# A change to a kernel

A Trainium2 kernel in raw Bass. Each change is traced through the code before it is run; then its result is given, and at the end why.

## The inputs

From the reference program:

~~~python
D_MODEL = 1024
BATCH = 1
SEQ = 512
DEPTH = 2
N_EVEN = (DEPTH + 1) // 2
N_ODD = DEPTH // 2
EPS = 1e-6
ROPE_THETA = 10000.0
BLOCK = 128
A_HEADS = 8
A_KV_HEADS = 2
A_GROUP = A_HEADS // A_KV_HEADS
A_HEAD_DIM = D_MODEL // 16
A_WINDOW = 128
A_WIDTH = A_HEADS * A_HEAD_DIM
A_KV_WIDTH = A_KV_HEADS * A_HEAD_DIM
B_WIDTH = D_MODEL // 2
POOL_WINDOWS = (2, 4, 8, 16)
B_GROUPS = len(POOL_WINDOWS)
B_GROUP_DIM = B_WIDTH // B_GROUPS
EVEN_IN = A_WIDTH + 2 * A_KV_WIDTH + B_WIDTH
C_HEADS = 8
C_NOPE = 64
C_ROPE = 32
C_VDIM = 64
C_Q_RANK = D_MODEL // 4
C_KV_RANK = D_MODEL // 8
C_WIDTH = C_HEADS * C_VDIM
D_WIDTH = D_MODEL // 2
D_BLOCKS = 8
D_BLOCK_DIM = D_WIDTH // D_BLOCKS
CONV_WIDTH = 4
LRU_C = 8.0
ODD_IN = C_Q_RANK + C_KV_RANK + C_ROPE + 2 * D_WIDTH
D_FF = 4 * D_MODEL
F32 = jnp.float32
DEPTH_2 = 1
PLE_DIM = 256
D_MIX = D_MODEL
HEAD_DIM = 64
RMS_EPS = 1e-6
CONV_W = D_MIX // 4
CONV_K = 3
NSA_HEADS = 6
NSA_KV_HEADS = 2
NSA_GROUP = NSA_HEADS // NSA_KV_HEADS
def setup_inputs(seed=0):
    out = dict(first_inputs(seed))
    for name, value in second_inputs(seed + 1).items():
        if name != "x":
            out[name + "_2"] = value
    return out
def setup_inputs(seed=0):
    import zlib
    import numpy as np
    out = dict(_drawn_inputs(seed))
    spreads = {}
    factors = {'e_norm_mix': 4.451,
     'e_sink': 8.0,
     'e_pool_scale': 4.474,
     'o_norm_mix': 3.407,
     'o_g_cq': 8.0,
     'o_g_ckv': 8.0,
     'o_conv_b': 10.306,
     'o_lru_ba': 64.0,
     'o_lru_bx': 64.0,
     'final_norm': 7.958,
     'conv_b_2': 28.294,
     'norm_mlp': 6.632,
     'norm_mix_2': 5.162,
     'cmp_pe_2': 23.27,
     'p_2': 8.0,
     'w_ple_gate_2': 8.0,
     'w_ple_proj_2': 8.0}
    for name, (base, spread) in spreads.items():
        noise = np.random.default_rng([zlib.crc32(name.encode()), seed]).standard_normal(out[name].shape)
        drawn = base * np.exp(spread * noise) if base else spread * noise
        out[name] = __import__('jax').numpy.asarray(drawn.astype(out[name].dtype))
    for name, factor in factors.items():
        out[name] = (out[name] * factor).astype(out[name].dtype)
    return out
~~~

## The kernel

This version passes the check below. Parts that the changes do not touch are left out, as marked.

~~~python
from contextlib import ExitStack
import concourse.bass as bass
import numpy as np
from concourse import mybir
F32 = mybir.dt.float32
F32R = mybir.dt.float32r
ALU = mybir.AluOpType
ACT = mybir.ActivationFunctionType
AX = mybir.AxisListType.X
P = 128
SEQ = 512
D = 1024
KT = D // P
TT = SEQ // P
FF = 4 * D
SUBS = 8
RING = 4
EPS = 1e-6
NEG = -1e30
EVEN_HEADS, EVEN_GROUP = 8, 4
LRU_C = 8.0
MLA_HEADS, NOPE, ROPE = 8, 64, 32
NSA_R, HD = 3, 64
CMP_BLOCK, CMP_STRIDE = 32, 16
# ... lines 25 to 34 stand in the diff
TILE0, SUB0, NTILES = {}, {}, {}
_t = _s = 0
for _name, _n, _k in STAGES:
    TILE0[_name], SUB0[_name], NTILES[_name] = _t, _s, _n
# ... lines 39 to 44 left out
    for name, tiles, k in STAGES:
# ... lines 46 to 72 left out
NORMS = [("even", 8), ("mlp0", 8), ("odd", 8), ("cq", 2), ("ckv", 1), ("mlp1", 8), ("final", 16),
         ("mix2", 0), ("out", 8)]
NORM, SQ0, NORM_TILES = {}, {}, dict(NORMS)
_t = 0
for _i, (_name, _n) in enumerate(NORMS):
    NORM[_name], SQ0[_name] = _i, _t
# ... lines 79 to 86 left out
    at, out = 0, {}
# ... lines 88 to 105 left out
def program(nc, x_t, stream, params, consts, ropes, invcnt, p_t, out_t):
    with ExitStack() as ctx:
        def sb(name, shape, dt=F32):
            return ctx.enter_context(nc.sbuf_tensor(name, shape, dt))
        def sem(name):
            return ctx.enter_context(nc.semaphore(name))
# ... lines 112 to 124 stand in the diff
        con = sb("con", [P, NCONST])
        par = sb("par", [P, NPARAM])
        negm = sb("negm", [P, 96])
        den = sb("den", [P, 96])
        rden = sb("rden", [P, 96])
        gates = sb("gates", [P, TT * 32])
        small = sb("small", [P, 16, 8])
        std = sb("std", [P, len(NORMS), TT])
        rtok = sb("rtok", [P, len(NORMS), TT])
# ... lines 134 to 136 left out
        bank = [ctx.enter_context(nc.psum_tensor(f"bank{i}", [P, SEQ], F32)) for i in range(8)]
        raw_in = [sem(f"raw_in{i}") for i in range(RING)]
        hi_made, lo_made, block_used = sem("hi_made"), sem("lo_made"), sem("block_used")
        acc_full, z_ready = sem("acc_full"), sem("z_ready")
        split_hi, split_lo = sem("split_hi"), sem("split_lo")
        sq_ready, sq_used = sem("sq_ready"), sem("sq_used")
        std_ready, rtok_ready, rms_full, rms_ready = sem("std_ready"), sem("rtok_ready"), sem("rms_full"), sem("rms_ready")
        x_in = [sem(f"x_in{m}") for m in range(KT)]
        par_in, con_in, rope_in, inv_in, p_in = (sem(s) for s in ("par_in", "con_in", "rope_in", "inv_in", "p_in"))
        rot_full, roped = sem("rot_full"), sem("roped")
        turned, v_tok = sem("turned"), sem("v_tok")
        s_full, masked, sink_put, exp_done = sem("s_full"), sem("masked"), sem("sink_put"), sem("exp_done")
        p_ready, pt_full, pt_ready, pv_done = sem("p_ready"), sem("pt_full"), sem("pt_ready"), sem("pv_done")
        o_out = sem("o_out")
# ... lines 151 to 157 stand in the diff
        log_den, lse_ready, lse_full, lse_exp = sem("log_den"), sem("lse_ready"), sem("lse_full"), sem("lse_exp")
        ls_max, ple_sig = sem("ls_max"), sem("ple_sig")
        vstep, y_ready, stored = sem("vstep"), sem("y_ready"), sem("stored")
        def c(name, lo=0, hi=None):
            a, b = CCOL[name]
            return con[:, a + lo:(b if hi is None else a + hi)]
        def g(name, i=0, n=1):
            return par[:, PCOL[name][0] + i:PCOL[name][0] + i + n]
        ident = c("ident")
# ... lines 167 to 170 left out
        z0, z1, z2 = Z(0), Z(1), Z(2)
        splits = {}
        def place(name, op, first, n):
            for i in range(n):
# ... lines 175 to 184 stand in the diff
            return ap.rearrange("p (a r) -> p r a", r=r)
        def residues(ap, r):
            return ap.rearrange("p (r a) -> p r a", r=r)
        def unit(u, family):
            if family == "even":
                lo, hi, b = u["lo"], u["hi"], slice(64 * u["g"], 64 * u["g"] + 64)
                off = P * (lo - u["qt"] + 1)
                return dict(q=z0(u["j"])[b, P * u["qt"]:P * (u["qt"] + 1)], k=z0(4)[b, P * lo:P * hi], n=P * (hi - lo),
                            mask=c("band", off, off + P * (hi - lo)), scale=HD ** -0.5, sink=4 * u["g"] + u["j"],
                            v=[z0(5)[:, P * t + 64 * u["g"]:P * t + 64 * u["g"] + 64] for t in range(lo, hi)],
                            out=(64 * u["g"], P * u["qt"]), gate=None)
# ... lines 196 to 204 stand in the diff
                qt, br = u["qt"], u["branch"]
                n = N_CMP if br == 0 else P * (qt + 1)
                col = 32 * qt + 9 * u["g"] + 3 * u["r"] + br
                return dict(q=z2(8 + u["r"])[b, P * qt:P * (qt + 1)], n=n,
                            k=cmpk[b, 0:N_CMP] if br == 0 else z2(11 + 2 * br)[b, 0:n],
                            mask=c("cmpmask", 32 * qt, 32 * qt + N_CMP) if br == 0 else c("causal", 640 - n, 640),
                            scale=HD ** -0.5, sink=None,
# ... lines 212 to 256 left out
        def _(pe):
            seen = {"split": 0}
            def need_split(name, i):
                n = SPLIT0[name] + i + 1
                if n > seen["split"]:
                    pe.wait_ge(split_lo, n)
                    seen["split"] = n
# ... lines 264 to 283 left out
            def linear(name, operand, n=SEQ, subs=None, after=None, headed=0):
                t0, s, ntiles = TILE0[name], SUB0[name], NTILES[name]
                nsub = {a: k for a, _, k in STAGES}[name]
                count = subs or (lambda i: nsub)
                end = s + sum(count(i) for i in range(ntiles))
                s += SUBS * headed
                for i in range(headed, ntiles):
                    t = t0 + i
                    if t >= 4:
                        pe.wait_ge(z_ready, t - 3)
                    for k in range(count(i)):
                        if s % SUBS == 0:
                            pe.wait_ge(lo_made, s // SUBS + 1)
                        hi, lo = operand(i, k)
                        mm = product(bank[4 + t % 4][:, 0:n], s // SUBS % RING, s % SUBS, hi, lo, k == 0, k == count(i) - 1)
                        s += 1
                        if (s % SUBS == 0 or s == end) and k < count(i) - 1:
                            mm.then_inc(block_used, 1)
                    mm.then_inc(acc_full, 1)
                    if after:
                        after(i)
            def split_operand(name):
                def operand(i, k):
                    need_split(name, k)
                    return splits[name, k]
                return operand
            def norm_sums(name, tiles=None):
                for m in range(NORM_TILES[name]) if tiles is None else tiles:
# ... lines 312 to 318 stand in the diff
                pe.wait_ge(rtok_ready, NORM[name] + 1)
# ... lines 320 to 337 stand in the diff
                    if turn_count[0] >= 2:
                        pe.wait_ge(v_tok, turn_count[0] - 1)
                    for t in range(TT):
# ... lines 341 to 350 stand in the diff
                            pe.wait_ge(masked, gu - 1)
                        pe.matmul(bank[2 + step % 2][:, 0:u["n"]], u["q"], u["k"], start=True, stop=True).then_inc(s_full, 1)
                    i = step - TURN_LAG
                    if 0 <= i < n:
# ... lines 355 to 358 left out
                        for a in range(0, u["n"], P):
                            w = min(P, u["n"] - a)
                            mm = pe.transpose(bank[4 + i % 2][0:w, a:a + P], probs(i, SEQ)[:, a:a + w], ident)
                        mm.then_inc(pt_full, 1)
# ... lines 363 to 380 left out
            def mlp(layer):
# ... lines 382 to 399 left out
                def down(i, j, first, last):
                    pe.wait_ge(lo_made, RING * i + (b1 + j + 1))
                    pe.wait_ge(mlp_lo, RING * i + (layer * FF // P + j + 1))
                    for m in range(KT):
                        if first and m == 4:
                            pe.wait_ge(z_ready, t1)
                        mm = product(bank[m][:, :], (b1 + j) % RING, m, mlp_op[:, 0, j % 2, :], mlp_op[:, 1, j % 2, :], first, last)
                        if last:
                            mm.then_inc(acc_full, 1)
                    if not last:
                        mm.then_inc(block_used, 1)
# ... lines 411 to 414 left out
                        down(i, j, False, False)
                for j in range(RING):
                    down(FF // P // RING - 1, j, False, j == RING - 1)
            pe.wait_ge(con_in, 16)
# ... lines 419 to 425 stand in the diff
            pe.wait_ge(v_tok, 1)
            pe.wait_ge(z_ready, TILE0["eout"])
            attention("even")
            linear("eout", lambda i, k: (need_split("pooled" if k >= 4 else "eattn", k % 4),
                                         splits["pooled" if k >= 4 else "eattn", k % 4])[1],
                   after=behind("mlp0"))
            mlp(0)
            pe.wait_ge(z_ready, TILE0["oin"])
# ... lines 434 to 455 stand in the diff
            mlp(1)
            pe.wait_ge(z_ready, TILE0["zin"])
            head("zin", "mix2", "final")
            norm_spread("final")
            norm_spread("mix2")
            def at_zin(n):
                if n == 8:
                    pe.wait_ge(silu_made, 1)
                    for t in range(TT):
                        mm = pe.transpose(bank[0][:, 32 * t:32 * (t + 1)], z2(17)[0:32, P * t:P * (t + 1)],
                                          ident[0:32, 0:32])
                    mm.then_inc(gates_turned, 1)
# ... lines 468 to 517 left out
        def _(act):
            prepared = [0]
            def prepare(n):
                while prepared[0] <= min(n, NBLOCKS - 1):
                    b = prepared[0]
                    act.wait_ge(raw_in[b % RING], 16 * (b // RING + 1))
                    if b >= RING:
                        what, count = BLOCK_END[b - RING]
                        act.wait_ge(acc_full if what == "tile" else block_used, count)
                    nc.scalar.activation(w_hi[:, b % RING, :], raw[:, b % RING, :], ACT.Copy).then_inc(hi_made, 1)
                    prepared[0] += 1
            def prepare_stage(name):
                i = [s[0] for s in STAGES].index(name)
                end = SUB0[STAGES[i + 1][0]] if i + 1 < len(STAGES) else NBLOCKS * SUBS
                prepare(end // SUBS - 1 + RING - 1)
            def hi_of(name, i, src, scale=1.0):
                nc.scalar.activation(splits[name, i][0], src, ACT.Copy, scale=scale).then_inc(split_hi, 1)
            def square(name, m, src, scale=1.0):
                q = SQ0[name] + m
                if q >= 2:
                    act.wait_ge(sq_used, q - 1)
# ... lines 539 to 545 stand in the diff
                    if stage:
                        prepare(SUB0[stage] // SUBS + m + RING - 1)
                    ready(m)
                    square(name, m, x[:, m, :])
                    if gain:
                        hi_of(name, m, x[:, m, :], g(gain, m))
# ... lines 552 to 561 stand in the diff
                        if u["sink"] is not None:
                            act.wait_ge(sink_put, gu + 1)
                        if step >= 4:
                            act.wait_ge(pt_full, gu - 3)
                        w = u["n"] + (u["sink"] is not None)
                        nc.scalar.activation(probs(step, w), tmp[:, step % 2, 0:w], ACT.Exp,
                                             bias=negm[:, step:step + 1], scale=-1.0,
                                             accum_out=den[:, step:step + 1]).then_inc(exp_done, 1)
                    i = step - TURN_LAG
                    if 0 <= i < n:
                        u, gu = units[i], u0 + i
                        act.wait_ge(pt_full, gu + 1)
                        if i >= 2:
                            act.wait_ge(pv_done, gu - 1)
                        w, m = (u["n"] + P - 1) // P * P, min(P, u["n"])
                        nc.scalar.activation(tmp[0:m, 4 + i % 2, 0:w], bank[4 + i % 2][0:m, 0:w],
                                             ACT.Copy).then_inc(pt_ready, 1)
                    for k in groups_after(family, step):
                        evacuate(k)
# ... lines 581 to 649 left out
            for i in range(4):
                act.wait_ge(z_ready, TILE0["pool"] + i + 1)
                hi_of("pooled", i, z0(10 + i))
            def even_out(k):
                if k == 0:
                    act.wait_ge(acc_full, TILE0["pool"] + 4)
                group_done("even", k)
                hi_of("eattn", k, bank[(GROUP0["even"] + k) % 2][:, :])
            attention("even", even_out)
            act.dma_start(rope[:, :, :], ropes[1]).then_inc(rope_in, 16)
# ... lines 660 to 694 stand in the diff
            prepare_stage("ukn")
            prepare_stage("uv")
# ... lines 697 to 710 stand in the diff
            for m in range(KT):
                act.wait_ge(z_ready, TILE0["down1"] + m + 1)
                square("final", 2 * m, x[:, m, :])
# ... lines 714 to 716 left out
            act.wait_ge(src_ready, 14)
            nc.scalar.activation(std[:, NORM["mix2"], :], small[:, 11, 0:TT], ACT.Sqrt, bias=c("eps"),
                                 scale=1.0 / D).then_inc(std_ready, 1)
# ... lines 720 to 769 left out
        def _(dve):
            steps = [0]
            def mark(ins):
                ins.then_inc(vstep, 1)
                steps[0] += 1
                return steps[0]
            def step(ins):
                dve.wait_ge(vstep, mark(ins))
            TTn, TS, STT = nc.vector.tensor_tensor, nc.vector.tensor_scalar, nc.vector.scalar_tensor_tensor
            def lo_of(name, i, src, scale=None):
                e = SPLIT0[name] + i
                dve.wait_ge(split_hi, e + 1)
                hi, lo = splits[name, i]
                if scale is None:
                    return TTn(lo, src, hi.bitcast(F32), ALU.subtract).then_inc(split_lo, 1)
                return STT(lo, src, scale, hi.bitcast(F32), ALU.mult, ALU.subtract).then_inc(split_lo, 1)
            def spread(name, slot=0, then=None, gain=None):
                k = NORM[name]
                dve.wait_ge(std_ready, k + 1)
                if gain is None:
                    nc.vector.reciprocal(rtok[:, k, :], std[:, k, :]).then_inc(rtok_ready, 1)
                else:
                    step(nc.vector.reciprocal(small[:, 9, 0:TT], std[:, k, :]))
                    TTn(rtok[:, k, :], small[:, 9, 0:TT], gain, ALU.mult).then_inc(rtok_ready, 1)
                if then:
# ... lines 795 to 801 stand in the diff
                    if ready:
                        ready(m)
                    lo_of(name, m, x[:, m, :], g(gain, m))
                spread(name)
            def taken(name, i):
                t = TILE0[name] + i
                dve.wait_ge(acc_full, t + 1)
                return bank[4 + t % 4]
            def scaled(name, i, out, slot=0, m=P):
                src = taken(name, i)
                TTn(out[0:m, :], src[0:m, :], rms[0:m, slot, :], ALU.mult).then_inc(z_ready, 1)
            def residual(name):
# ... lines 814 to 838 stand in the diff
                        inverted = mark(nc.vector.reciprocal(rden[:, i:i + 1], den[:, i:i + 1]))
                    if s < n:
                        u, gu = units[s], u0 + s
                        if s >= 2:
                            dve.wait_ge(exp_done, gu - 1)
                        if u["sink"] is not None:
                            col = small[:, 13, u["sink"]:u["sink"] + 1]
                            nc.vector.tensor_copy(tmp[:, s % 2, u["n"]:u["n"] + 1], col).then_inc(sink_put, 1)
                        dve.wait_ge(s_full, gu + 1)
                        nc.vector.tensor_tensor_reduce(
                            tmp[:, s % 2, 0:u["n"]], bank[2 + s % 2][:, 0:u["n"]], u["mask"], -u["scale"],
                            3e38 if u["sink"] is None else col, ALU.add, ALU.min, negm[:, s:s + 1]).then_inc(masked, 1)
# ... lines 851 to 886 left out
            def cut_conv(out, src, taps, w, bias, done=None):
                at = [i for i, s in enumerate(taps) if s == 0][0]
                step(TS(out, src, w(at), bias, ALU.mult, ALU.add))
                others = [i for i, s in enumerate(taps) if s]
                for i in others:
                    a, b = max(0, -taps[i]), SEQ - max(0, taps[i])
                    ins = STT(out[:, a:b], src[:, a + taps[i]:b + taps[i]], w(i), out[:, a:b], ALU.mult, ALU.add)
                    if done is not None and i == others[-1]:
                        ins.then_inc(done, 1)
                    else:
                        step(ins)
            def log_decay():
# ... lines 899 to 911 left out
                TS(small[:, 14, :], small[:, 9, :], -LRU_C, None, ALU.mult).then_inc(sp_made, 1)
                TS(small[:, 15, :], small[:, 9, :], -LRU_C / 2, None, ALU.mult).then_inc(sp_made, 1)
            dve.wait_ge(par_in, 16)
            TS(small[:, 13, :], g("sink", 0, 8), -1.0, None, ALU.mult)
            norm("even", "g_even", lambda m: dve.wait_ge(x_in[m], 16))
            log_decay()
# ... lines 918 to 924 stand in the diff
            for grp in range(4):
                u = z0(6 + grp)
                dve.wait_ge(z_ready, TILE0["ein"] + 6 + grp + 1)
                if grp:
                    dve.wait_ge(src_ready, grp)
                else:
                    dve.wait_ge(roped, 5)
# ... lines 932 to 946 left out
            for i in range(4):
                src = taken("pool", i)
                TS(z0(10 + i), src[:, :], g("pool_scale", i), None, ALU.mult).then_inc(z_ready, 1)
            for i in range(4):
                lo_of("pooled", i, z0(10 + i))
            def even_out(k):
                src = group_bank("even", k)
                lo_of("eattn", k, src[:, :])
            dve.wait_ge(src_ready, 4)
            attention("even", even_out)
            residual("eout")
# ... lines 958 to 1019 stand in the diff
            mlp(1)
            def second_norm():
                first = rtok[:, NORM["final"], :]
                step(TTn(small[:, 11, 4:8], first, first, ALU.mult))
                TTn(small[:, 11, 0:TT], small[:, 11, 4:8], bank[0][:, TT:2 * TT], ALU.mult).then_inc(src_ready, 1)
# ... lines 1025 to 1028 left out
            def code_positions():
                for i in range(4):
                    kv, half = i // 2, i % 2
# ... lines 1032 to 1137 left out
def sub_blocks(w, cols=None):
    k, _ = w.shape
    if cols is not None:
        wide = np.zeros((k, len(cols)), w.dtype)
        there = np.asarray(cols) >= 0
        wide[:, there] = w[:, np.asarray(cols)[there]]
        w = wide
    m = w.shape[1]
    if m % P:
        w = np.concatenate([w, np.zeros((k, P - m % P), w.dtype)], axis=1)
    return w.reshape(k // P, P, -1, P).transpose(2, 0, 1, 3)
# ... lines 1149 to 1154 left out
def padded(blocks):
    blocks = blocks.reshape(-1, P, P)
    short = -len(blocks) % SUBS
    return np.concatenate([blocks, np.zeros((short, P, P), blocks.dtype)]) if short else blocks
def heads(n_pairs, stride, offset=0, dh=64):
    return [offset + dh * (j + stride * s) + i for j in range(n_pairs) for s in range(2) for i in range(dh)]
def weight_stream(a):
    span = lambda lo, n: list(range(lo, lo + n))
    out = []
    ein = heads(4, 4) + span(512, 768)
    out.append(padded(sub_blocks(a["e_w_in"][0], ein)))
    out.append(padded(a["e_w_pool"][0]))
    rows = heads(4, 4) + span(512, 512)
    out.append(padded(sub_blocks(a["e_w_out"][0][rows])))
    def mlp(layer):
        out.append(padded(sub_blocks(a["w_mlp1"][layer])))
# ... lines 1171 to 1182 stand in the diff
    out.append(padded(sub_blocks(a["o_w_ukv"][0], ukn)))
    uv = [P * h + 64 + i for h in range(MLA_HEADS) for i in range(64)]
    out.append(padded(sub_blocks(a["o_w_ukv"][0], uv)))
    out.append(padded(sub_blocks(a["o_w_out"][0])))
# ... lines 1187 to 1191 left out
    tiles = sub_blocks(a["w_in_2"][0], zin)[ZIN]
# ... lines 1193 to 1199 left out
    gate, proj = sub_blocks(a["w_ple_gate_2"][0]), sub_blocks(a["w_ple_proj_2"][0])
    out.append(padded(np.concatenate([gate, proj], axis=1)))
# ... lines 1202 to 1205 left out
    tiles = lambda v: v.reshape(-1, P).T
    pe = a["cmp_pe_2"][0].transpose(2, 0, 1).reshape(HD, 2 * CMP_BLOCK)
    w2 = pair_diagonal(a["cmp_w2_2"][0])
    bias = np.stack([a["o_lru_ba"][0], a["o_lru_bx"][0]], axis=1)
# ... lines 1210 to 1216 left out
    return np.ascontiguousarray(np.concatenate([parts[n].reshape(P, w) for n, w in PARAM_COLS], axis=1))
# ... lines 1218 to 1226 left out
    rot = np.zeros((2, P, P))
    for first, half, which in ((0, 32, 0), (64, 32, 0), (64, 16, 1)):
# ... lines 1229 to 1237 left out
    return np.concatenate([parts[k].reshape(P, w) for k, w in CONST_COLS], axis=1).astype(np.float32)
# ... lines 1239 to 1241 left out
    for layer, first, half, n in ((0, 0, 32, 4), (1, 64, 16, 2)):
# ... lines 1243 to 1266 left out
~~~

## The check

Each version is built for the chip and then run in the instruction-level simulator with its race detector on. The run must end, and the outputs must be finite and agree with the reference within bounds. A version can fail by a data race, a semaphore race, a deadlock, NaN or inf, wrong values, a read of memory that it has not written, or a refusal by the build. The simulator fills memory that was never written with NaN and refuses most reads of bytes that still belong to an earlier tile.

## Change 1, to the kernel above

~~~diff
--- before.py
+++ after.py
@@ -25,10 +25,12 @@
 N_CMP = (SEQ - CMP_BLOCK) // CMP_STRIDE + 1
 DILATIONS = (1, 4, 16)
 STAGES = [("ein", 10, 8), ("pool", 4, 1), ("eout", 8, 8), ("up0", 32, 8), ("down0", 8, 32),
-          ("oin", 12, 8), ("lru", 16, 1), ("uq", 8, 2), ("ukn", 8, 1), ("uv", 4, 1), ("oout", 8, 8),
+          ("oin", 6, 8), ("lru_a", 8, 1), ("oin_b", 2, 8), ("lru_b", 8, 1), ("oin_c", 4, 8), ("uq", 8, 2), ("ukn", 8, 1), ("uv", 4, 1), ("oout", 8, 8),
           ("up1", 32, 8), ("down1", 8, 32), ("zin", 6, 8),
           *((f"{kind}{i}", n, 8) for i in range(8) for kind, n in (("zin_by", 1), ("cmp", 0))),
           ("zin_rest", 19, 8), ("out2", 8, 8), ("ple", 16, 5)]
+OIN = [4, 5, 6, 7, 8, 9, 10, 11, 0, 1, 2, 3]
+LRU_UNITS = [0, 4, 1, 5, 2, 6, 3, 7]
 ZIN = [11, 12, 13, 14, 16, 17, 27, 28, 29, 15, 2, 4, 3, 5, 0, 1, 6, 7, 18, 19, 20, 30, 31, 32, 8, 9, 10,
        21, 22, 23, 24, 25, 26]
 assert sorted(ZIN) == list(range(33))
@@ -112,13 +114,14 @@
         arena = sb("arena", [P, 49, SEQ])
         base = nc.sbuf_base - 49 * SEQ * 4
         opA = nc.alloc_sbuf_tensor_at("opA", [P, 2, KT, SEQ], F32R, offset=base)
+        op_any = nc.alloc_sbuf_tensor_at("op_any", [P, 49, SEQ], F32R, offset=base)
         opC = nc.alloc_sbuf_tensor_at("opC", [P, 2, KT, SEQ], F32R, offset=base + 33 * SEQ * 4)
         x = sb("x", [P, KT, SEQ])
         raw = sb("raw", [P, RING, D])
         w_hi = sb("w_hi", [P, RING, D], F32R)
         w_lo = sb("w_lo", [P, RING, D], F32R)
         mlp_op = sb("mlp_op", [P, 2, 2, SEQ], F32R)
-        more = nc.alloc_sbuf_tensor_at("more", [P, 2, SEQ], F32, offset=nc.sbuf_base - 4 * SEQ * 4)
+        more = nc.alloc_sbuf_tensor_at("more", [P, 4, SEQ], F32, offset=nc.sbuf_base - 4 * SEQ * 4)
         tmp = sb("tmp", [P, 6, SEQ])
         rms = sb("rms", [P, 3, SEQ])
         rope = sb("rope", [P, 2, SEQ])
@@ -151,7 +154,7 @@
         relu_made, mlp_hi, mlp_lo = sem("relu_made"), sem("mlp_hi"), sem("mlp_lo")
         src_ready = sem("src_ready")
         key_rope = sem("key_rope")
-        gate_sig, decay_made, beta_sq, beta_made, gelu_made = (sem(s) for s in ("gate_sig", "decay_made", "beta_sq", "beta_made", "gelu_made"))
+        decay_made, beta_sq, beta_made, gelu_made = (sem(s) for s in ("decay_made", "beta_sq", "beta_made", "gelu_made"))
         lam_act, sp_made = sem("lam_act"), sem("sp_made")
         silu_made, hid_in, hid_sig, hid_made, cmp_full, cmp_ready = (sem(s) for s in ("silu_made", "hid_in", "hid_sig", "hid_made", "cmp_full", "cmp_ready"))
         gates_turned, gates_ready = sem("gates_turned"), sem("gates_ready")
@@ -175,10 +178,22 @@
                 splits[name, i] = (op[:, 0, first + i, :], op[:, 1, first + i, :])
         for name, op, first, n in (
                 ("even", opC, 0, 8), ("pool", opC, 0, 4), ("pooled", opC, 4, 4), ("eattn", opC, 0, 4),
-                ("mlp0", opA, 0, 8), ("odd", opA, 0, 8), ("xc", opA, 0, 4), ("cq", opA, 4, 2), ("ckv", opA, 6, 1),
-                ("lru", opA, 4, 4), ("mattn", opA, 0, 4), ("mlp1", opC, 0, 8), ("mix2", opC, 0, 8),
+                ("mlp0", opA, 0, 8), ("odd", opA, 0, 8), ("ckv", opA, 6, 1), ("mlp1", opC, 0, 8), ("mix2", opC, 0, 8),
                 ("conv2", opC, 0, 2), ("nsa", opC, 2, 3), ("dil", opC, 5, 3), ("ple", opA, 0, 8)):
             place(name, op, first, n)
+        for i in range(4):
+            splits["xc", i] = splits["cq", i % 2] = (mlp_op[:, 0, i % 2, :], mlp_op[:, 1, i % 2, :])
+            splits["lru", i] = (op_any[:, 16 + 4 + i, :], op_any[:, 16 + 8 + i, :])
+            splits["mattn", i] = (op_any[:, (4, 5, 12, 13)[i], :], op_any[:, 16 + (0, 1, 14, 15)[i], :])
+        mla_q = [arena[:, i, :] for i in (0, 1, 2, 3, 8, 9, 10, 11)]
+        mla_k = [z1(i) for i in (12, 13, 16, 17, 20, 21, 24, 25)]
+        mla_v = [z1(28), z1(29), arena[:, 7, :], arena[:, 15, :]]
+        def decay_tmp(u):
+            return z1(4 + u) if u < 4 else tmp[:, u - 4, :]
+        def gate(kind, u):
+            return 8 * (u // 4) + 4 * kind + u % 4
+        def gate_tile(kind, u):
+            return z1(12 + gate(kind, u))
         opE = nc.alloc_sbuf_tensor_at("opE", [P, 2, 4, SEQ], F32R, offset=base + 18 * SEQ * 4)
         place("cmp", opE, 0, 4)
         def dilate(ap, r):
@@ -196,9 +211,9 @@
             if family == "mla":
                 h, qt = u["h"], u["qt"]
                 at = 64 * (h % 2)
-                return dict(q=z1(12 + h)[0:96, P * qt:P * (qt + 1)], k=z1(20 + h)[0:96, :], n=SEQ,
+                return dict(q=mla_q[h][0:96, P * qt:P * (qt + 1)], k=mla_k[h][0:96, :], n=SEQ,
                             mask=c("causal", 0, SEQ), scale=(NOPE + ROPE) ** -0.5, sink=None,
-                            v=[z1(28 + h // 2)[:, P * t + at:P * t + at + 64] for t in range(TT)],
+                            v=[mla_v[h // 2][:, P * t + at:P * t + at + 64] for t in range(TT)],
                             out=(at, P * qt), gate=None)
             b = slice(64 * u["g"], 64 * u["g"] + 64)
             if "r" in u:
@@ -312,7 +327,7 @@
                     pe.wait_ge(sq_ready, SQ0[name] + m + 1)
                     for t in range(TT):
                         col = t + (TT * (m % 2) if name == "final" else 0)
-                        mm = pe.matmul(bank[0][:, col:col + 1], tmp[:, 4 + (SQ0[name] + m) % 2, P * t:P * (t + 1)], c("ones"),
+                        mm = pe.matmul(bank[2 if name == "ckv" else 0][:, col:col + 1], tmp[:, 4 + (SQ0[name] + m) % 2, P * t:P * (t + 1)], c("ones"),
                                        start=(m == 0 and t == 0), stop=(m == NORM_TILES[name] - 1), skip_group_check=True)
                     mm.then_inc(sq_used, 1)
             def norm_spread(name):
@@ -320,18 +335,17 @@
                 if name == "mix2":
                     pe.wait_ge(rms_ready, NORM[name])
                 for t in range(TT):
-                    mm = pe.matmul(bank[1][:, P * t:P * (t + 1)], rtok[:, NORM[name], t:t + 1].broadcast_to([P, P]), ident,
+                    mm = pe.matmul(bank[3 if name == "ckv" else 1][:, P * t:P * (t + 1)], rtok[:, NORM[name], t:t + 1].broadcast_to([P, P]), ident,
                                    start=True, stop=True)
                 mm.then_inc(rms_full, 1)
             def behind(name):
                 return lambda i: norm_sums(name, [i - 2]) if i >= 2 else None
             turn_count = [0]
-            def rotate(first, tiles, rot, m):
-                for i, (tile, ready) in enumerate(tiles):
-                    pe.wait_ge(z_ready, ready)
-                    if i >= 2:
-                        pe.wait_ge(roped, first + i - 1)
-                    pe.matmul(bank[2 + i % 2][0:m, :], rot[0:m, 0:m], tile[0:m, :], start=True, stop=True).then_inc(rot_full, 1)
+            def rotate(n, tile, ready, rot, m, b):
+                pe.wait_ge(z_ready, ready)
+                if n >= 2:
+                    pe.wait_ge(roped, n - 1)
+                pe.matmul(bank[b][0:m, :], rot[0:m, 0:m], tile[0:m, :], start=True, stop=True).then_inc(rot_full, 1)
             def turn_values(tiles):
                 for tile, ready in tiles:
                     pe.wait_ge(z_ready, ready)
@@ -341,10 +355,11 @@
                         mm = pe.transpose(bank[turn_count[0] % 2][:, P * t:P * (t + 1)], tile[:, P * t:P * (t + 1)], ident)
                     mm.then_inc(turned, 1)
                     turn_count[0] += 1
-            def attention(family):
+            def attention(family, beside=lambda step: None):
                 units, u0 = FAMILY[family], UNIT0[family]
                 n = len(units)
                 for step in range(n + VALUE_LAG):
+                    beside(step)
                     if step < n:
                         u, gu = units[step], u0 + step
                         if step >= 2:
@@ -419,7 +434,8 @@
             head("ein", "even", "even")
             norm_spread("even")
             linear("ein", split_operand("even"), headed=HEAD)
-            rotate(0, [(z0(i), TILE0["ein"] + i + 1) for i in range(5)], c("rot_even"), P)
+            for i in range(5):
+                rotate(i, z0(i), TILE0["ein"] + i + 1, c("rot_even"), P, 2 + i % 2)
             turn_values([(z0(5), TILE0["ein"] + 6)])
             linear("pool", lambda i, k: (need_split("pool", i), splits["pool", i])[1])
             pe.wait_ge(roped, 5)
@@ -434,22 +450,33 @@
             head("oin", "odd", "odd")
             norm_spread("odd")
             linear("oin", split_operand("odd"), headed=HEAD)
-            linear("lru", lambda i, k: (need_split("xc", i % 4), splits["xc", i % 4])[1])
-            norm_sums("cq")
-            norm_spread("cq")
+            for part, at in (("a", 0), ("b", 2)):
+                linear(f"lru_{part}", lambda i, k: (need_split("xc", at + i // 4), splits["xc", at + i // 4])[1])
+                if part == "a":
+                    linear("oin_b", split_operand("odd"))
+            linear("oin_c", split_operand("odd"), after=lambda i: norm_sums("cq", [i - 2]) if i >= 2 else None)
             norm_sums("ckv")
-            norm_spread("ckv")
-            linear("uq", split_operand("cq"))
+            def spread_ranks(i):
+                if i == 2:
+                    norm_spread("cq")
+                    norm_spread("ckv")
+                    rotate(5, z1(3), TILE0["oin_c"] + 4, c("rot_mla"), 96, 2)
+            linear("uq", split_operand("cq"), after=spread_ranks)
+            for h in range(2):
+                rotate(6 + h, mla_q[h], TILE0["uq"] + h + 1, c("rot_mla"), 96, 3 - h)
             linear("ukn", split_operand("ckv"))
             linear("uv", split_operand("ckv"))
-            rotate(5, [(z1(3), TILE0["oin"] + 4)] + [(z1(12 + h), TILE0["uq"] + h + 1) for h in range(MLA_HEADS)],
-                   c("rot_mla"), 96)
-            turn_values([(z1(28 + i), TILE0["uv"] + i + 1) for i in range(4)])
-            pe.wait_ge(roped, 14)
-            pe.wait_ge(key_rope, MLA_HEADS)
+            turn_values([(mla_v[i], TILE0["uv"] + i + 1) for i in range(4)])
             pe.wait_ge(v_tok, 5)
             pe.wait_ge(z_ready, TILE0["oout"])
-            attention("mla")
+            def beside_mla(step):
+                h = step // 4 + 2
+                if step % 4 == 1 and h < MLA_HEADS:
+                    rotate(6 + h, mla_q[h], TILE0["uq"] + h + 1, c("rot_mla"), 96, 6 + h % 2)
+                if step % 4 == 0 and step // 4 < MLA_HEADS:
+                    pe.wait_ge(roped, 7 + step // 4)
+                    pe.wait_ge(key_rope, step // 4 + 1)
+            attention("mla", beside_mla)
             linear("oout", lambda i, k: (need_split("lru" if k >= 4 else "mattn", k % 4),
                                          splits["lru" if k >= 4 else "mattn", k % 4])[1],
                    after=behind("mlp1"))
@@ -539,7 +566,7 @@
                 nc.scalar.activation(tmp[:, 4 + q % 2, :], src, ACT.Square, scale=scale).then_inc(sq_ready, 1)
             def root(name, n):
                 act.wait_ge(sq_used, SQ0[name] + NORM_TILES[name])
-                nc.scalar.activation(std[:, NORM[name], :], bank[0][:, 0:TT], ACT.Sqrt, bias=c("eps"),
+                nc.scalar.activation(std[:, NORM[name], :], bank[2 if name == "ckv" else 0][:, 0:TT], ACT.Sqrt, bias=c("eps"),
                                      scale=1.0 / n).then_inc(std_ready, 1)
             def norm(name, gain, ready, stage=None):
                 for m in range(KT):
@@ -552,10 +579,11 @@
                 root(name, D)
             def rows(stage):
                 return lambda m: act.wait_ge(z_ready, TILE0[stage] + m + 1)
-            def attention(family, evacuate):
+            def attention(family, evacuate, beside=lambda step: None):
                 units, u0 = FAMILY[family], UNIT0[family]
                 n = len(units)
                 for step in range(n + VALUE_LAG + 1):
+                    beside(step)
                     if step < n:
                         u, gu = units[step], u0 + step
                         act.wait_ge(masked, gu + 1)
@@ -660,35 +688,62 @@
             norm("mlp0", "g_mlp0", rows("eout"), "eout")
             mlp(0)
             norm("odd", "g_odd", rows("down0"))
-            prepare_stage("oin")
-            for i in range(4):
-                act.wait_ge(src_ready, 4 + i + 1)
-                act.wait_ge(acc_full, TILE0["oin"] + 12)
-                hi_of("xc", i, z1(28 + i))
-            prepare_stage("lru")
-            for i in range(16):
-                act.wait_ge(z_ready, TILE0["lru"] + i + 1)
-                nc.scalar.activation(z1(12 + i), z1(12 + i), ACT.Sigmoid).then_inc(gate_sig, 1)
+            b = SUB0["oin"] // SUBS
+            half = len(LRU_UNITS) // 2
+            def xc_hi(part):
+                for i in (2 * part, 2 * part + 1):
+                    act.wait_ge(src_ready, 4 + i + 1)
+                    if part:
+                        act.wait_ge(acc_full, TILE0["oin_b"])
+                    hi_of("xc", i, z1(28 + i))
+            def gates_of(part):
+                t0 = TILE0["lru_b" if part else "lru_a"]
+                act.wait_ge(z_ready, t0)
+                for i in range(2 * half):
+                    act.wait_ge(acc_full, t0 + i + 1)
+                    u, kind = LRU_UNITS[half * part + i // 2], i % 2
+                    nc.scalar.activation(gate_tile(kind, u), bank[4 + (t0 + i) % 4][:, :], ACT.Sigmoid,
+                                         bias=g("gate_b", gate(kind, u))).then_inc(z_ready, 1)
+            def decays_of(part):
+                for i in range(half):
+                    u = LRU_UNITS[half * part + i]
+                    act.wait_ge(z_ready, TILE0["lru_b" if part else "lru_a"] + 2 * half)
+                    nc.scalar.activation(decay_tmp(u), gate_tile(0, u), ACT.Exp,
+                                         scale=small[:, 14, u:u + 1]).then_inc(decay_made, 1)
+                    nc.scalar.activation(gate_tile(0, u), gate_tile(0, u), ACT.Tanh,
+                                         scale=small[:, 15, u:u + 1]).then_inc(decay_made, 1)
+                    if i == 1:
+                        prepare(b + (14 if part else 11))
+            def betas_of(part):
+                for i in range(half * part, half * (part + 1)):
+                    act.wait_ge(beta_sq, i + 1)
+                    u = LRU_UNITS[i]
+                    nc.scalar.activation(decay_tmp(u), decay_tmp(u), ACT.Sqrt, scale=-1.0).then_inc(beta_made, 1)
             act.wait_ge(sp_made, 2)
-            def decay_tmp(u):
-                return z1(4 + u) if u < 4 else tmp[:, u - 4, :]
-            def gate_tile(kind, u):
-                return z1(12 + 8 * (u // 4) + 4 * kind + u % 4)
-            for u in range(8):
-                act.wait_ge(gate_sig, 8 * (u // 4) + u % 4 + 1)
-                nc.scalar.activation(decay_tmp(u), gate_tile(0, u), ACT.Exp, scale=small[:, 14, u:u + 1]).then_inc(decay_made, 1)
-                nc.scalar.activation(gate_tile(0, u), gate_tile(0, u), ACT.Tanh, scale=small[:, 15, u:u + 1]).then_inc(decay_made, 1)
-            for u in range(8):
-                act.wait_ge(beta_sq, u + 1)
-                nc.scalar.activation(decay_tmp(u), decay_tmp(u), ACT.Sqrt, scale=-1.0).then_inc(beta_made, 1)
+            prepare(b + 6)
+            xc_hi(0)
+            prepare(b + 9)
+            gates_of(0)
+            prepare(b + 10)
+            xc_hi(1)
+            decays_of(0)
+            prepare(b + 12)
+            gates_of(1)
+            prepare(b + 13)
+            betas_of(0)
             for j in range(4):
                 nc.scalar.activation(z1(8 + j), z1(8 + j), ACT.Gelu_apprx_tanh).then_inc(gelu_made, 1)
-            act.wait_ge(src_ready, 12)
+            decays_of(1)
+            betas_of(1)
             for m in range(2):
+                act.wait_ge(z_ready, TILE0["oin_c"] + m + 1)
                 square("cq", m, z1(m))
                 hi_of("cq", m, z1(m), g("g_cq", m))
+                prepare(b + 15 + m)
             root("cq", 2 * P)
+            act.wait_ge(z_ready, TILE0["oin_c"] + 3)
             square("ckv", 0, z1(2))
+            act.wait_ge(acc_full, TILE0["oin_c"] + 4)
             hi_of("ckv", 0, z1(2), g("g_ckv"))
             root("ckv", P)
             prepare_stage("uq")
@@ -697,14 +752,16 @@
             act.wait_ge(roped, 6)
             for h in range(MLA_HEADS):
                 act.wait_ge(z_ready, TILE0["ukn"] + h + 1)
-                nc.scalar.activation(z1(20 + h)[64:96, :], z1(3)[64:96, :], ACT.Copy).then_inc(key_rope, 1)
-            for i in range(4):
-                act.wait_ge(acc_full, TILE0["uv"] + 4)
-                hi_of("lru", i, z1(8 + i))
+                nc.scalar.activation(mla_k[h][64:96, :], z1(3)[64:96, :], ACT.Copy).then_inc(key_rope, 1)
+            def beside_mla(step):
+                if step in (2, 4, 6, 8):
+                    i = step // 2 - 1
+                    act.wait_ge(src_ready, 8 + i + 1)
+                    hi_of("lru", i, z1(8 + i))
             def mla_out(k):
                 group_done("mla", k)
                 hi_of("mattn", k, bank[(GROUP0["mla"] + k) % 2][:, :])
-            attention("mla", mla_out)
+            attention("mla", mla_out, beside_mla)
             norm("mlp1", "g_mlp1", rows("oout"), "oout")
             mlp(1)
             act.wait_ge(src_ready, 13)
@@ -795,7 +852,7 @@
                     dve.wait_ge(rtok_ready, k + 1)
                     then()
                 dve.wait_ge(rms_full, k + 1)
-                nc.vector.tensor_copy(rms[:, slot, :], bank[1][:, :]).then_inc(rms_ready, 1)
+                nc.vector.tensor_copy(rms[:, slot, :], bank[3 if name == "ckv" else 1][:, :]).then_inc(rms_ready, 1)
                 dve.wait_ge(rms_ready, k + 1)
             def norm(name, gain, ready=None):
                 for m in range(KT):
@@ -814,25 +871,25 @@
                 for m in range(KT):
                     src = taken(name, m)
                     TTn(x[:, m, :], src[:, :], x[:, m, :], ALU.add).then_inc(z_ready, 1)
-            def rotate(first, tiles, m):
-                for i, tile in enumerate(tiles):
-                    dve.wait_ge(rot_full, first + i + 1)
-                    if i >= 2:
-                        dve.wait_ge(roped, first + i - 1)
-                    a, b = tmp[0:m, 2 * (i % 2), :], tmp[0:m, 2 * (i % 2) + 1, :]
-                    mark(TTn(a, tile[0:m, :], rope[0:m, 0, :], ALU.mult))
-                    step(TTn(b, bank[2 + i % 2][0:m, :], rope[0:m, 1, :], ALU.mult))
-                    TTn(tile[0:m, :], a, b, ALU.add).then_inc(roped, 1)
+            def rotate(n, tile, m, b, scratch):
+                dve.wait_ge(rot_full, n + 1)
+                if n:
+                    dve.wait_ge(roped, n)
+                one, two = (t[0:m, :] for t in scratch)
+                mark(TTn(one, tile[0:m, :], rope[0:m, 0, :], ALU.mult))
+                step(TTn(two, bank[b][0:m, :], rope[0:m, 1, :], ALU.mult))
+                TTn(tile[0:m, :], one, two, ALU.add).then_inc(roped, 1)
             values = [0]
             def turn_values(tiles):
                 for tile in tiles:
                     values[0] += 1
                     dve.wait_ge(turned, values[0])
                     nc.vector.tensor_copy(tile, bank[(values[0] - 1) % 2][:, :]).then_inc(v_tok, 1)
-            def attention(family, evacuate):
+            def attention(family, evacuate, beside=lambda step: None):
                 units, u0 = FAMILY[family], UNIT0[family]
                 n = len(units)
                 for s in range(n + VALUE_LAG + 1):
+                    beside(s)
                     i = s - NORM_LAG
                     if 0 <= i < n:
                         dve.wait_ge(exp_done, u0 + i + 1)
@@ -918,7 +975,8 @@
             for i in range(10):
                 scaled("ein", i, z0(i))
             dve.wait_ge(rope_in, 16)
-            rotate(0, [z0(i) for i in range(5)], P)
+            for i in range(5):
+                rotate(i, z0(i), P, 2 + i % 2, (tmp[:, 2 * (i % 2), :], tmp[:, 2 * (i % 2) + 1, :]))
             turn_values([z0(5)])
             dve.wait_ge(inv_in, 16)
             wide = [tmp[:, 2 * i:2 * i + 2, :].rearrange("p a b -> p (a b)") for i in range(2)]
@@ -958,62 +1016,92 @@
             norm("mlp0", "g_mlp0")
             mlp(0)
             norm("odd", "g_odd")
-            for i in range(12):
-                scaled("oin", i, z1(i))
-            for j in range(4):
-                dve.wait_ge(z_ready, TILE0["oin"] + 4 + j + 1)
-                cut_conv(z1(28 + j), z1(4 + j), (-2, -1, 0, 1), lambda i, j=j: g("conv_w", 4 * i + j), g("conv_b", j),
+            def conv(j):
+                dve.wait_ge(z_ready, TILE0["oin"] + j + 1)
+                cut_conv(z1(28 + j), z1(4 + j), (-2, -1, 0, 1), lambda i: g("conv_w", 4 * i + j), g("conv_b", j),
                          src_ready)
-            for j in range(4):
-                lo_of("xc", j, z1(28 + j))
-            for i in range(16):
-                src = taken("lru", i)
-                TS(z1(12 + i), src[:, :], g("gate_b", i), None, ALU.add).then_inc(z_ready, 1)
-            def decay_tmp(u):
-                return z1(4 + u) if u < 4 else tmp[:, u - 4, :]
-            def gate_tile(kind, u):
-                return z1(12 + 8 * (u // 4) + 4 * kind + u % 4)
-            for u in range(8):
-                dve.wait_ge(decay_made, 2 * u + 2)
+            def lru_decay(pos):
+                u = LRU_UNITS[pos]
+                dve.wait_ge(decay_made, 2 * pos + 2)
                 e, r = decay_tmp(u), gate_tile(0, u)
                 step(STT(e, e, 1.0, r, ALU.add, ALU.mult))
                 step(TS(r, e, 1.0, None, ALU.add))
                 STT(e, r, 1.0, e, ALU.add, ALU.mult).then_inc(beta_sq, 1)
-            for u in range(8):
-                dve.wait_ge(gate_sig, 8 * (u // 4) + 4 + u % 4 + 1)
+            def lru_scan(pos):
+                u = LRU_UNITS[pos]
                 ig = gate_tile(1, u)
                 step(TTn(ig, ig, z1(28 + u % 4), ALU.mult))
-                dve.wait_ge(beta_made, u + 1)
+                dve.wait_ge(beta_made, pos + 1)
                 step(TTn(ig, ig, decay_tmp(u), ALU.mult))
                 back = slice(None, None, -1) if u >= 4 else slice(None)
                 ins = nc.vector.tensor_tensor_scan(decay_tmp(u)[:, back], gate_tile(0, u)[:, back], ig[:, back], 0.0,
                                                    ALU.mult, ALU.add)
                 step(ins)
-                if u >= 4:
-                    j = u - 4
-                    step(TTn(decay_tmp(j), decay_tmp(j), decay_tmp(u), ALU.add))
-                    dve.wait_ge(gelu_made, j + 1)
-                    TTn(z1(8 + j), z1(8 + j), decay_tmp(j), ALU.mult).then_inc(src_ready, 1)
+            def lru_out(j):
+                step(TTn(decay_tmp(j), decay_tmp(j), decay_tmp(4 + j), ALU.add))
+                dve.wait_ge(gelu_made, j + 1)
+                TTn(z1(8 + j), z1(8 + j), decay_tmp(j), ALU.mult).then_inc(src_ready, 1)
+            for j in range(2):
+                scaled("oin", j, z1(OIN[j]))
+                conv(j)
+            scaled("oin", 2, z1(OIN[2]))
+            for j in range(2):
+                lo_of("xc", j, z1(28 + j))
+            scaled("oin", 3, z1(OIN[3]))
+            conv(2)
+            scaled("oin", 4, z1(OIN[4]))
+            conv(3)
+            scaled("oin", 5, z1(OIN[5]))
+            for j in range(2, 4):
+                lo_of("xc", j, z1(28 + j))
+            dve.wait_ge(z_ready, TILE0["oin_b"])
+            for i in range(2):
+                scaled("oin_b", i, z1(OIN[6 + i]))
+                lru_decay(2 * i)
+                lru_decay(2 * i + 1)
+            dve.wait_ge(z_ready, TILE0["oin_c"])
+            for i in range(2):
+                lru_scan(2 * i)
+                lru_scan(2 * i + 1)
+                scaled("oin_c", i, z1(OIN[8 + i]))
+                lru_out(i)
+            lru_decay(4)
+            lru_decay(5)
+            scaled("oin_c", 2, z1(OIN[10]))
+            lru_decay(6)
+            lru_decay(7)
             for m in range(2):
                 lo_of("cq", m, z1(m), g("g_cq", m))
+            scaled("oin_c", 3, z1(OIN[11]))
             spread("cq", 1)
             lo_of("ckv", 0, z1(2), g("g_ckv"))
             spread("ckv", 2)
+            dve.wait_ge(rope_in, 32)
+            dve.wait_ge(z_ready, TILE0["oin_c"] + 4)
+            rotate(5, z1(3), 96, 2, (more[:, 2, :], more[:, 3, :]))
             for h in range(MLA_HEADS):
-                scaled("uq", h, z1(12 + h), 1, 96)
+                scaled("uq", h, mla_q[h], 1, 96)
+                if h in (1, 3):
+                    lru_scan(h + 3)
+                    lru_scan(h + 4)
+                    lru_out(h // 2 + 2)
+            for h in range(2):
+                rotate(6 + h, mla_q[h], 96, 3 - h, (more[:, 2, :], more[:, 3, :]))
             for h in range(MLA_HEADS):
-                scaled("ukn", h, z1(20 + h), 2, 64)
+                scaled("ukn", h, mla_k[h], 2, 64)
             for i in range(4):
-                scaled("uv", i, z1(28 + i), 2)
-            dve.wait_ge(rope_in, 32)
-            rotate(5, [z1(3)] + [z1(12 + h) for h in range(MLA_HEADS)], 96)
-            turn_values([z1(28 + i) for i in range(4)])
-            for i in range(4):
-                lo_of("lru", i, z1(8 + i))
+                scaled("uv", i, mla_v[i], 2)
+            turn_values(mla_v)
+            def beside_mla(step):
+                h = (step - 2) // 4 + 2
+                if step % 4 == 2 and h < MLA_HEADS:
+                    rotate(6 + h, mla_q[h], 96, 6 + h % 2, (more[:, 2, :], more[:, 3, :]))
+                if step in (2, 4, 6, 8):
+                    lo_of("lru", step // 2 - 1, z1(8 + step // 2 - 1))
             def mla_out(k):
                 src = group_bank("mla", k)
                 lo_of("mattn", k, src[:, :])
-            attention("mla", mla_out)
+            attention("mla", mla_out, beside_mla)
             residual("oout")
             TTn(small[:, 12, :], g("g_final", 0, 8), g("g_mix2", 0, 8), ALU.mult).then_inc(src_ready, 1)
             norm("mlp1", "g_mlp1")
@@ -1171,12 +1259,13 @@
         out.append(padded(sub_blocks(a["w_mlp2"][layer]).transpose(1, 0, 2, 3)))
     mlp(0)
     oin = span(0, 384) + [-1] * 64 + span(384, 32) + [-1] * 32 + span(416, 1024)
-    out.append(padded(sub_blocks(a["o_w_in"][0], oin)))
+    oin = sub_blocks(a["o_w_in"][0], oin)[OIN]
     gates = np.stack([a["o_lru_wa"][0], a["o_lru_wx"][0]], axis=1)
     lru = np.zeros((2, 2, 4, P, P), gates.dtype)
     lru[:, :, :, :64, :64] = gates[:, :, 0::2]
     lru[:, :, :, 64:, 64:] = gates[:, :, 1::2]
-    out.append(padded(lru))
+    lru = np.stack([lru[u // 4, kind, u % 4] for u in LRU_UNITS for kind in range(2)])
+    out += [padded(part) for part in (oin[:6], lru[:8], oin[6:8], lru[8:], oin[8:])]
     uq = [96 * h + i if i < 96 else -1 for h in range(MLA_HEADS) for i in range(P)]
     out.append(padded(sub_blocks(a["o_w_uq"][0], uq)))
     ukn = [P * h + i if i < 64 else -1 for h in range(MLA_HEADS) for i in range(P)]
~~~

### Trace

1. Inventory, in diff order.
- STAGES splits oin/lru into oin 6, lru_a 8, oin_b 2, lru_b 8, oin_c 4. OIN and LRU_UNITS give the tile orders.
- `op_any` aliases the arena. `more` grows from 2 to 4 tiles. `gate_sig` is removed.
- xc and cq splits move to `mlp_op`. lru and mattn splits move to `op_any`. mla_q, mla_k and mla_v get new tiles.
- ckv norm sums and spread move to banks 2 and 3.
- `rotate` becomes one call with explicit bank and scratch. `attention` gains `beside`.
- PE, ACT and DVE schedules of the odd layer are interleaved. ACT now increments z_ready.
- weight_stream is reordered to match.

2. Tile and block numbers. With T = TILE0["oin"], oin is T..T+5, lru_a T+6..T+13, oin_b T+14..T+15, lru_b T+16..T+23, oin_c T+24..T+27, uq from T+28. The total of 28 equals the old 12+16. Blocks from b are 6+1+2+1+4 = 14, so uq holds b+14 and b+15. The stream appends `oin[:6], lru[:8], oin[6:8], lru[8:], oin[8:]`, the same sequence.

3. Do two engines incrementing z_ready mix? `gates_of` first does `act.wait_ge(z_ready, t0)`, with t0 = T+6, after DVE's sixth oin evacuation. DVE resumes only after `dve.wait_ge(z_ready, TILE0["oin_b"])`, which is T+14, after all eight ACT increments. For lru_b the pair is T+16 and T+24. The producers therefore alternate with full handovers.

4. Is xc 2 written over xc 0 while PE reads it? Tiles 0..3 of lru_a use xc 0 and 4..7 use xc 1, matching units 0,4 and 1,5. `xc_hi(1)` has `act.wait_ge(acc_full, TILE0["oin_b"])`, so all lru_a matmuls are complete. Its lo half follows split_hi. cq then overwrites xc 2 and 3 after `z_ready, TILE0["oin_c"] + m + 1`. That needs acc_full of oin_c, issued after lru_b; the Trainium skill (TensorE) states that MATMULs complete in program order. Both reuses are ordered.

5. Weight preparation. `prepare(b + 10)` needs lru_a's block finished, after gates_of(0). `prepare(b + 11)` needs b+7, the first oin_b block, and PE can reach it because lru_a's banks were evacuated. `prepare(b + 13)` needs b+9 (lru_b), after gates_of(1). `prepare(b + 16)` needs b+12 (oin_c tile 2), whose following norm sum of cq 0 has its square already issued. No cycle appears.

6. Decay, scan and output. For pos 0, DVE waits decay_made 2, increments beta_sq, and ACT answers with beta_made 1. At pos 7 the waits are decay_made 16 and beta_made 8. `lru_scan(0)` and `(1)` cover units 0 and 4, so `lru_out(0)` has both decay_tmp(0) and decay_tmp(4). gate_sig's former consumer ran on ACT output; beta_made now covers it, since the beta activations follow the gates in ACT order and wait for values derived from them. The gelu of tiles 8..11 follows the z_ready wait for T+16. These counts fit.

7. lru splits. The opA range and the z1(0..31) range fit z1 beginning at arena tile 16; Z's own lines are left out. Hi is then z1(4+i), lo is z1(8+i), the latter in place over its source. ACT waits `src_ready, 8 + i + 1`, incremented by lru_out after it read decay_tmp(i). Lo waits on split_hi, after ACT's read. The in-place subtraction covers exactly the same elements.

8. Where does `more` lie? It is placed at `nc.sbuf_base - 4 * SEQ * 4` immediately after `mlp_op = sb("mlp_op", [P, 2, 2, SEQ], F32R)`. mlp_op takes 2*2*512*4 = 8192 bytes per partition, and 4*512*4 = 8192, so `more` begins at mlp_op's first byte. Hence more[:, 0] and more[:, 1] are mlp_op[:, 0, 0] and mlp_op[:, 0, 1]. The enlarged view adds more[:, 2] = mlp_op[:, 1, 0] (bytes 4096..6143) and more[:, 3] = mlp_op[:, 1, 1] (6144..8191).

9. Who owns those bytes during uq? `splits["cq", i % 2] = (mlp_op[:, 0, i % 2, :], mlp_op[:, 1, i % 2, :])`, so more[:, 2] is cq 0's lo and more[:, 3] is cq 1's lo. uq has 8 tiles of 2 sub-products, each using both cq splits through `split_operand("cq")`.

10. When does the rotation write them? DVE runs `rotate(5, z1(3), 96, 2, (more[:, 2, :], more[:, 3, :]))` before its first uq `scaled`. Its waits are rope_in, z_ready T+28, rot_full 6 and roped 5. rot_full 6 comes from PE's `spread_ranks` at i == 2, after uq tile 2. PE tiles 3..7 still remain.

11. Could a PE wait hold tile 3 back? For t = T+31 it is `pe.wait_ge(z_ready, t - 3)`, value T+28, satisfied by oin_c's last tile before DVE enters rotate. need_split has already seen both cq entries. No roped wait stands before uq tile 3. lo_made concerns weight block b+14, already needed by tile 0: tiles 0..3 occupy its eight subs. Thus tile 3's reads of bytes 4096..8191, partitions 0..95, have no ordering against the two DVE products.

12. Tile 4 waits z_ready T+29, which DVE gives only after rotate 5 was issued. It therefore reads rope products in place of the lo parts, and so do tiles 5..7. `product`'s body is left out, but it is handed lo as an operand. Wrong query values follow as well.

13. Other rotations. rotate(6) and rotate(7) on DVE follow the uq evacuations: rot_full 7 is issued by PE after all uq tiles, so those are safe for cq. In the attention, cq is dead and the same scratch is free. The bank 2 root read for ckv also precedes PE's rotate 5 through std_ready and rtok_ready.

14. Ranking. The first fault met is rotate 5's scratch writes overlapping uq tile 3's reads, unordered on every schedule. The corrupted lo operands for tiles 4..7 come later. The race detector is forecast to report a data race on the mlp_op/more bytes.

Verdict before the run: it fails with a data race (chance of passing: 4 in 100).

### Result

The version failed with a data race.

~~~text
RaceCondition: Single-core race (core 0)
WRITE(more_52) without proper synchronization with prior op READ(mlp_op) which is PE instruction #2666, but this WRITE is only synchronized with PE instructions through #2664.
Prior Instruction I-2146 :  PE Matmult out=[dt.float32@bank5_set:[[512, 128], [1, 512]]] in=[dt.float32r@mlp_op_set+1024:[[2048, 128], [1, 512]], dt.float32r@w_hi_set+1792:[[4096, 128], [1, 128]]] start_tensor_calc=False stop_tensor_calc=False tile_size=(128, 128) tile_position=(0, 0) 
Current Instruction I-9076 : DVE TensorTensor wait:S[roped]>=5 out=[dt.float32@more_52_set+1024:[[2048, 96], [1, 512]]] in=[dt.float32@arena_set+9728:[[25088, 96], [1, 512]], dt.float32@rope_set:[[1024, 96], [1, 512]]] op=AluOpType.mult  update:S[vstep]++1
~~~

## Trying a fix

Steps 10 and 11 of the trace found this: the write I-9076 at `more_52_set+1024` is `rotate(5, ...)` filling `more[:, 2]`, and the read I-2146 at `mlp_op_set+1024` is a `uq` matmul on the lo half of `cq` 0, #2666, past the synchronized #2664.

~~~diff
--- before.py
+++ after.py
@@ -1079,5 +1079,5 @@
             dve.wait_ge(rope_in, 32)
             dve.wait_ge(z_ready, TILE0["oin_c"] + 4)
-            rotate(5, z1(3), 96, 2, (more[:, 2, :], more[:, 3, :]))
+            rotate(5, z1(3), 96, 2, (mla_q[4], mla_q[5]))
             for h in range(MLA_HEADS):
                 scaled("uq", h, mla_q[h], 1, 96)
~~~

`mla_q[4]` and `mla_q[5]` are arena tiles 8 and 9. Their last readers, the `odd` lo operands, end with `oin_c`, whose `acc_full` DVE has awaited. They receive queries only at `h` 4 and 5, after the `vstep` waits in `lru_scan`. Rotations 6 onward may keep `more`, since `uq` has ended by then. The remaining risk is an unseen use of those tiles or a later fault in the attention that the stop hid; neither appears in the printed lines. Chance of passing: 82 in 100.

The patched version passed the check.

The pass confirms that rotation 5's scratch was the fault and that arena tiles 8 and 9 were free there; it shows nothing of a chip, where the patched version was not run. The patch cures the fault and gives up only the use of `more` in this one rotation, not its early place. By the printed lines, issuing rotation 5 after `uq` on both PE and DVE would also do, but it gives up that early place; it was not run.

## Why change 1 failed

The deciding rule, that two accesses to the same bytes need an order when at least one of them is a write, comes from the message and from the Trainium skill's big-picture page: unsynced concurrent access to the same memory is a real hazard. Before the change, `cq` lay in `opA` and the rotations took their scratch from `tmp`, so the two shared no byte. A chip would be harmed: tiles 4 to 7 take rope products as lo operands.

The trace in hindsight. The forecast was right, and by the real cause. Steps 8 to 11 decided it.

Step 11 is false in one point: "No roped wait stands before uq tile 3". PE's `rotate(5, ...)` at `i == 2` waits for `roped` >= 4. The five even rotations already met that, so the finding stands.

Step 12's wrong lo operands for tiles 4 to 7 have the same cause and are gone in the patched version; the wrong values themselves were not run. It rested on `product`, whose body is left out; the message confirms that its lo operand is read.

Step 7 assumed that z1 begins at arena tile 16. Offset 9728 = 19\*512 for `z1(3)` confirms it. Step 6 is false in one reason: `beta_made` does not cover the dropped `gate_sig` wait, because `lru_scan` reads and writes `ig` in its first product, before `dve.wait_ge(beta_made, pos + 1)`. The order comes from `z_ready`, which ACT's sigmoids increment and on which DVE waits with `dve.wait_ge(z_ready, TILE0["oin_c"])` before the first scan; the finding stands. The other orderings closed in steps 3 to 6 and 13 agree with the simulator pass, which settles nothing about a chip.

To carry over. When an operand moves into a buffer that has an alias placed by address, or such an alias grows, compute the byte ranges. Where they overlap, check that each write through the alias is ordered after the last read of the operand, or that the alias's use ends before the operand is written. A wait for a matmul in the middle of the reading stage does not cover the reads after it.
